# A change to a kernel

A Trainium2 kernel in raw Bass. Each change is traced through the code before it is run; then its result is given, and at the end why.

## The inputs

From the reference program:

~~~python
D_MODEL = 1024
BATCH = 1
SEQ = 256
DEPTH = 1
HEAD_DIM = 64
MOBA_HEADS = 8
SB_HEADS = 8
MOBA_WIDTH = MOBA_HEADS * HEAD_DIM
SB_WIDTH = SB_HEADS * HEAD_DIM
MOBA_BLOCK = 256
MOBA_TOPK = 3
MOBA_Q_CHUNK = 16
SB_Q_BLOCK = 128
MEM_TOKENS = 256
X_HEADS = 4
X_HEAD_DIM = 128
X_WIDTH = X_HEADS * X_HEAD_DIM
D_FF = 4 * D_MODEL
IN_COLS = 3 * MOBA_WIDTH + 3 * SB_WIDTH + 2 * D_MODEL
RMS_EPS = 1e-6
NEG = -1e30
kernel_name = "hybrid_moba_stickbreak_gated_block"
_drawn_inputs = setup_inputs
def setup_inputs(seed: int = 0) -> dict:
    key = jax.random.key(seed)
    ks = jax.random.split(key, 20)
    def w(k, shape, fan_in):
        return jax.random.normal(k, shape, jnp.float32) * (fan_in ** -0.5)
    def gain(k, shape):
        return 1.0 + 0.02 * jax.random.normal(k, shape, jnp.float32)
    L = DEPTH
    return {
        "x": jax.random.normal(ks[0], (BATCH, SEQ, D_MODEL), jnp.float32),
        "mem": jax.random.normal(ks[1], (BATCH, MEM_TOKENS, D_MODEL), jnp.float32),
        "g_mix": gain(ks[2], (L, D_MODEL)),
        "w_in": w(ks[3], (L, D_MODEL, IN_COLS), D_MODEL),
        "w_br_moba": w(ks[4], (L, MOBA_WIDTH, D_MODEL), MOBA_WIDTH),
        "w_br_sb": w(ks[5], (L, SB_WIDTH, D_MODEL), SB_WIDTH),
        "w_out": w(ks[6], (L, D_MODEL, D_MODEL), D_MODEL),
        "g_cross": gain(ks[7], (L, D_MODEL)),
        "g_mem": gain(ks[8], (L, D_MODEL)),
        "w_xq": w(ks[9], (L, D_MODEL, X_WIDTH), D_MODEL),
        "w_xkv": w(ks[10], (L, D_MODEL, 2 * X_WIDTH), D_MODEL),
        "w_xo": w(ks[11], (L, X_WIDTH, D_MODEL), X_WIDTH),
        "g_mlp": gain(ks[12], (L, D_MODEL)),
        "w_up": w(ks[13], (L, D_MODEL, D_FF), D_MODEL),
        "w_down": w(ks[14], (L, D_FF, D_MODEL), D_FF),
        "g_final": gain(ks[15], (D_MODEL,)),
    }
def setup_inputs(seed=0):
    import zlib
    import numpy as np
    out = dict(_drawn_inputs(seed))
    spreads = {}
    factors = {'g_mix': 5.273, 'g_cross': 8.0, 'g_mem': 8.0, 'g_mlp': 9.989, 'g_final': 8.056}
    for name, (base, spread) in spreads.items():
        noise = np.random.default_rng([zlib.crc32(name.encode()), seed]).standard_normal(out[name].shape)
        drawn = base * np.exp(spread * noise) if base else spread * noise
        out[name] = __import__('jax').numpy.asarray(drawn.astype(out[name].dtype))
    for name, factor in factors.items():
        out[name] = (out[name] * factor).astype(out[name].dtype)
    return out
~~~

## The kernel

This version passes the check below. Parts that the changes do not touch are left out, as marked.

~~~python
import concourse.bass as bass
from concourse import mybir
from contextlib import ExitStack
P = 128
def hybrid_layer(nc, x, mem, g_mix, w_in, w_br_moba, w_br_sb, w_out, g_cross, g_mem,
                 w_xq, w_xkv, w_xo, g_mlp, w_up, w_down, g_final, out):
    fp32, f32r = mybir.dt.float32, mybir.dt.float32r
    ACT, ALU = mybir.ActivationFunctionType, mybir.AluOpType
    AX = mybir.AxisListType.X
    SEQ, D = x.shape[1], x.shape[2]
    TOK = SEQ // P
    KT = D // P
    HEADS, DH = 8, 64
    WIDTH = HEADS * DH
    XH, XDH = 4, 128
    XW = XH * XDH
    FF = w_up.shape[2]
    RING, RAW = 4, 2
    CH = 2048
    PAIRS = FF // (2 * P)
    EPS, NEG = 1e-6, -1e30
# ... lines 22 to 25 left out
    stream = []
# ... lines 27 to 30 left out
    GATE0 = len(stream)
# ... lines 32 to 47 left out
    UP0 = len(stream)
    stream += [by_cols(w_up, 0, 8, 0, 256), by_cols(w_up, 0, 8, 256, 256), by_cols(w_down, 0, 2, 0, 1024)]
    LOOP0 = len(stream)
    ITERS = (PAIRS - 2) // 2
    LAST = LOOP0 + 4 * ITERS
# ... lines 53 to 58 left out
    with ctx:
# ... lines 60 to 69 left out
        def sb(name, shape, dt=fp32, over=None):
            return place(name, shape, dt, over)[0]
        def sem(name):
            return ctx.enter_context(nc.semaphore(name))
        raw = sb("raw", [P, RAW, CH])
        w_hi = sb("w_hi", [P, RING, CH], f32r)
        w_lo = sb("w_lo", [P, RING, CH], f32r)
        res = sb("res", [P, TOK, D])
        hT_hi = sb("hT_hi", [P, KT, SEQ], f32r)
        hT_lo = sb("hT_lo", [P, KT, SEQ], f32r)
        mT_hi = sb("mT_hi", [P, KT, SEQ], f32r)
        mT_lo = sb("mT_lo", [P, KT, SEQ], f32r)
        qkT, o = place("qkT", [P, 16, SEQ])
# ... lines 83 to 85 left out
        v_tok, o = place("v_tok", [P, TOK, 2 * WIDTH])
        mkT = sb("mkT", [P, XH, SEQ], over=o)
        mv_tok = sb("mv_tok", [P, TOK, XW], over=o + 4096)
        gfin = sb("gfin", [P, D], over=o)
        gateT, o = place("gateT", [P, 16, SEQ])
        xs = sb("xs", [P, TOK, D], over=o)
        mem_tok = sb("mem_tok", [P, TOK, D], over=o + 8192)
# ... lines 93 to 95 left out
        mo_u = sb("mo_u", [P, 2, 384])
        mo_pT = sb("mo_pT", [P, 2, 384])
        sb_aT = sb("sb_aT", [P, 2, 384])
        sb_t = sb("sb_t", [P, 384])
        sb_sp = sb("sb_sp", [P, 2, 384])
# ... lines 101 to 103 left out
        x_pT = sb("x_pT", [P, XH, 512], over=o + 8192)
        relu = sb("relu", [P, 2, 512], over=o)
        relu2 = sb("relu2", [P, 2, 512], over=o + 4096)
        ident = sb("ident", [P, P])
        neg_tri = sb("neg_tri", [P, P])
# ... lines 109 to 116 stand in the diff
        rstd = sb("rstd", [P, 5, 2])
        mo_max = sb("mo_max", [P, 2])
# ... lines 119 to 124 stand in the diff
        x_sum = sb("x_sum", [P, XH, 2])
        x_rsum = sb("x_rsum", [P, XH, 2])
        assert at[0] <= nc.sbuf_usable_end
        X, MEM, X1, X2, X3 = range(5)
        G_MIX, G_CROSS, G_MEM, G_MLP = range(0, 32, 8)
# ... lines 130 to 136 stand in the diff
        pool_step, dve_step = sem("pool_step"), sem("dve_step")
# ... lines 138 to 144 stand in the diff
        hi_done = {n: sem(f"{s}_hi_done") for n, s in NAMES.items()}
        lo_done = {n: sem(f"{s}_lo_done") for n, s in NAMES.items()}
        qk_evac, v_evac, gate_evac = sem("qk_evac"), sem("v_evac"), sem("gate_evac")
        mo_s, mo_biased, mo_exp, mo_normed = sem("mo_s"), sem("mo_biased"), sem("mo_exp"), sem("mo_normed")
        mo_t, mo_pt, mo_av = sem("mo_t"), sem("mo_pt"), sem("mo_av")
        sb_z, sb_abs, sb_e, sb_ln = sem("sb_z"), sem("sb_abs"), sem("sb_e"), sem("sb_ln")
        sb_raw, sb_c = sem("sb_raw"), sem("sb_c")
        sb_exp, sb_av = sem("sb_exp"), sem("sb_av")
        att_hi, att_lo = sem("att_hi"), sem("att_lo")
        sig_ready = sem("sig_ready")
        mixed, mix_hi, mix_lo = sem("mixed"), sem("mix_hi"), sem("mix_lo")
        x1_ready, x2_ready = sem("x1_ready"), sem("x2_ready")
        mk_evac, mv_evac, xq_evac = sem("mk_evac"), sem("mv_evac"), sem("xq_evac")
        x_s, x_biased, x_exp, x_normed = sem("x_s"), sem("x_biased"), sem("x_exp"), sem("x_normed")
        x_t, x_pt, x_av, xo_hi, xo_lo = sem("x_t"), sem("x_pt"), sem("x_av"), sem("xo_hi"), sem("xo_lo")
        u_relu, u_sq, u_hi, u_lo = sem("u_relu"), sem("u_sq"), sem("u_hi"), sem("u_lo")
        tile_done, x3_ready, fin = sem("tile_done"), sem("x3_ready"), sem("fin")
        block = ctx.enter_context(nc.Block())
        @block.sync
        def _(sp):
            def load(c, src, slot, used=None):
                if used is not None:
                    sp.wait_ge(w_lo_ready, used)
                sp.dma_start(raw[:, slot, :].rearrange("p (k n) -> p k n", k=src.shape[1]), src)\
# ... lines 169 to 176 stand in the diff
            with sp.Fori(0, ITERS) as i:
                for j in range(4):
                    src = (up_cols if j % 2 == 0 else down_rows)(2 * i + (2 + j // 2 if j % 2 == 0 else 1 + j // 2))
                    load(None, src, (LOOP0 + j) % RAW, 4 * i + (LOOP0 + j - RAW + 1))
            load(LAST, by_cols(w_down, 2 * (PAIRS - 1), 2, 0, 1024), LAST % RAW, LAST - RAW + 1)
            sp.wait_ge(x_av, XH)
            sp.dma_start(gfin[:, :], g_final.rearrange("(a d) -> a d", a=1).to_broadcast([P, D])).then_inc(gfin_in, 16)
            for t in range(TOK):
                sp.wait_ge(fin, t + 1)
                sp.dma_start(out[0, t * P:(t + 1) * P, :], xs[:, t, :]).then_inc(stored, 16)
            sp.wait_ge(stored, 16 * TOK)
        @block.gpsimd
        def _(pool):
            steps = [0]
            def step(ins):
                steps[0] += 1
                ins.then_inc(pool_step, 1)
                pool.wait_ge(pool_step, steps[0])
            nc.gpsimd.memset(half[:, :], -0.5).then_inc(half_ready, 1)
            step(nc.gpsimd.memset(ident[:, :], 0.0))
            nc.gpsimd.affine_select(out=ident[:, :], in_=ident[:, :], compare_op=ALU.not_equal, fill=1.0, base=0,
                                    pattern=[[-1, P]], channel_multiplier=1).then_inc(ident_ready, 1)
            def rsqrt(n, t0=0, t1=TOK):
                step(nc.gpsimd.tensor_scalar(var[:, n, t0:t1], stat[:, n, t0:t1], 1.0 / D, EPS, ALU.mult, ALU.add))
                nc.gpsimd.tensor_tensor(rstd[:, n, t0:t1], var[:, n, t0:t1], half[:, t0:t1], ALU.pow)\
                    .then_inc(rstd_ready, 1)
            pool.wait_ge(half_ready, 1)
            pool.wait_ge(sumsq_act, 1)
            pool.wait_ge(sumsq_dve, 1)
            rsqrt(X)
            step(nc.gpsimd.memset(neg_ones[:, :], -1.0))
            nc.gpsimd.affine_select(out=neg_tri[:, :], in_=neg_ones[:, :], compare_op=ALU.is_ge, fill=0.0, base=0,
                                    pattern=[[-1, P]], channel_multiplier=1).then_inc(masks_ready, 1)
# ... lines 210 to 213 left out
            nc.gpsimd.tensor_copy(ident_r[:, :], ident[:, :]).then_inc(masks_ready, 1)
            step(nc.gpsimd.iota(alibi[:, 0, :], pattern=[[1, SEQ]], base=-P, channel_multiplier=-1,
                                allow_small_or_imprecise_dtypes=True))
            for h in range(HEADS - 1, -1, -1):
                step(nc.gpsimd.tensor_scalar(alibi[:, h, :], alibi[:, 0, :], 2.0 ** (-8.0 * (h + 1) / HEADS), 0.0,
                                             ALU.mult, ALU.add))
            for h in range(HEADS):
                last = nc.gpsimd.affine_select(out=alibi[:, h, :], in_=alibi[:, h, :], compare_op=ALU.is_ge, fill=NEG,
                                               base=P, pattern=[[-1, SEQ]], channel_multiplier=1)
                last.then_inc(alibi_ready, 1)
            pool.wait_ge(sumsq_dve, 2)
# ... lines 225 to 234 stand in the diff
            return bank[banks[k // per]][:, SEQ * (k % per):SEQ * (k % per) + SEQ]
        def bank_full(n, k):
            per = T_BANKS[n][1]
            return (k // per + 1) * per
        def flat(t):
            return t.rearrange("p b t -> p (b t)")
        @block.scalar
# ... lines 242 to 248 stand in the diff
                if used is not None:
                    act.wait_ge(w_used, used)
                copy(w_hi[:, slot, :], raw[:, rslot, :], ACT.Copy).then_inc(w_hi_ready, 1)
            def split(c):
                split_hi(c % RING, c % RAW, 16 * (c // RAW + 1), c - RING + 1 if c >= RING else None)
            def high_T(n, k, dst, g):
                act.wait_ge(transposed[n], bank_full(n, k))
# ... lines 256 to 276 stand in the diff
                    split(12)
# ... lines 278 to 299 stand in the diff
                copy(sb_t[:, :], sb_t[:, :], ACT.Ln, bias=1.0).then_inc(sb_ln, 1)
                act.wait_ge(mo_biased, h + 1)
                for q, (a, b) in enumerate(((0, 128), (128, 384))):
# ... lines 303 to 320 stand in the diff
            for n in range(2):
                for b in range(2):
                    s = gateT[:, 8 * b + 4 * n:8 * b + 4 * n + 4, :]
                    copy(s, s, ACT.Sigmoid).then_inc(sig_ready, 1)
                if n == 0:
                    split(24)
            for j in range(4):
                act.wait_ge(mixed, j + 1)
                copy(flat(mixT_hi[:, 2 * j:2 * j + 2, :]), gated_a[:, j % 2, :], ACT.Copy).then_inc(mix_hi, 1)
# ... lines 330 to 334 left out
            act.wait_ge(w_used, MK[1] + 1)
            copy(flat(mkT[:, 2:4, :]), bank[4][:, :], ACT.Copy).then_inc(mk_evac, 1)
# ... lines 337 to 345 left out
            for h in range(XH):
                act.wait_ge(x_biased, h + 1)
                for t in range(TOK):
                    last = copy(x_p[:, h, SEQ * t:SEQ * t + SEQ], bank[h][:, SEQ * t:SEQ * t + SEQ], ACT.Exp,
                                bias=x_bias[:, h, t:t + 1], scale=x_scale[:, t:t + 1],
                                accum_out=x_sum[:, h, t:t + 1])
# ... lines 352 to 358 left out
            for p in range(2):
                act.wait_ge(x_av, 2 * p + 2)
                copy(flat(aT_hi[:, 2 * p:2 * p + 2, :]), bank[p][:, :], ACT.Copy).then_inc(xo_hi, 1)
# ... lines 362 to 366 left out
            def square_relu(b, used, relu_free, mine):
                act.wait_ge(w_used, used)
                if relu_free is not None:
                    act.wait_ge(u_sq, relu_free)
                copy(relu[:, b, :], bank[b][:, :], ACT.Relu).then_inc(u_relu, 1)
                act.wait_ge(u_relu, mine)
                copy(flat(aT_hi[:, 4 + 2 * b:6 + 2 * b, :]), relu[:, b, :], ACT.Square).then_inc(u_hi, 1)
            square_relu(0, UP0 + 1, None, 1)
            square_relu(1, UP0 + 2, None, 2)
            with act.Fori(0, ITERS) as i:
                for j in range(2):
                    for s in (2 * j + 1, 2 * j + 2):
# ... lines 379 to 386 stand in the diff
            def step(ins):
                steps[0] += 1
                ins.then_inc(dve_step, 1)
                dve.wait_ge(dve_step, steps[0])
            sub = ALU.subtract
            def low(dst, whole, high):
                return nc.vector.tensor_tensor(dst, whole, high.bitcast(fp32), sub)
            def split_lo(slot, rslot, hi):
                dve.wait_ge(w_hi_ready, hi)
                low(w_lo[:, slot, :], raw[:, rslot, :], w_hi[:, slot, :]).then_inc(w_lo_ready, 1)
            def split(c):
                split_lo(c % RING, c % RAW, c + 1)
            def low_T(n, k, hi, lo, g):
                dve.wait_ge(hi_done[n], bank_full(n, k))
                nc.vector.scalar_tensor_tensor(lo[:, k, :], t_tile(n, k), gT[:, g + k:g + k + 1],
                                               hi[:, k, :].bitcast(fp32), ALU.mult, sub).then_inc(lo_done[n], 1)
# ... lines 403 to 427 stand in the diff
                    .then_inc(mem_scaled, 1)
            for k in range(KT):
                low_T(MEM, k, mT_hi, mT_lo, G_MEM)
                if k == 3:
# ... lines 432 to 443 stand in the diff
                for q, (a, b, c) in enumerate(((0, 128, 128), (128, 384, 0))):
                    last = nc.vector.tensor_tensor_reduce(out=mo_u[:, h % 2, a:b], in0=bank[MO_S][:, a:b],
                                                          in1=alibi[:, h, c:SEQ], scale=1.0, scalar=-3e38,
# ... lines 447 to 472 stand in the diff
                dve.wait_ge(w_used, BR0 + 2 * n + 1)
                dve.wait_ge(sig_ready, 2 * n + 1)
                if j >= 2:
                    dve.wait_ge(mix_hi, j - 1)
                nc.vector.tensor_tensor(gated_a[:, jj, :], bank[4 * n + jj][:, :], flat(gateT[:, 2 * j:2 * j + 2, :]),
                                        ALU.mult)
                dve.wait_ge(w_used, BR0 + 2 * n + 2)
# ... lines 480 to 484 left out
                dve.wait_ge(mix_hi, j + 1)
                low(flat(mixT_lo[:, 2 * j:2 * j + 2, :]), gated_a[:, jj, :], flat(mixT_hi[:, 2 * j:2 * j + 2, :]))\
                    .then_inc(mix_lo, 1)
                if j == 1:
                    split(25)
# ... lines 490 to 501 stand in the diff
            add_residual(0, OUT0 + 4, (0, 1, 2, 3), x1_ready)
            dve.wait_ge(x1_ready, TOK)
            for t in range(TOK):
                last = sum_squares(xs[:, t, :], res[:, t, :], X1, t)
            last.then_inc(sumsq_dve, 1)
            split(32)
# ... lines 508 to 510 left out
            dve.wait_ge(rstd_ready, 3)
            step(nc.vector.tensor_scalar(x_scale[:, :], rstd[:, X1, :], XDH ** -0.5, None, ALU.mult))
            for h in range(XH):
# ... lines 514 to 516 left out
                nc.vector.scalar_tensor_tensor(x_bias[:, h, :], x_max[:, h, :], -1.0, x_scale[:, :], ALU.mult,
                                               ALU.mult).then_inc(x_biased, 1)
            split(34)
            for h in range(XH):
                dve.wait_ge(x_exp, h + 1)
                step(nc.vector.reciprocal(x_rsum[:, h, :], x_sum[:, h, :]))
                for t in range(TOK):
                    s = x_p[:, h, SEQ * t:SEQ * t + SEQ]
                    last = nc.vector.tensor_scalar(s, s, x_rsum[:, h, t:t + 1], None, ALU.mult)
# ... lines 526 to 541 left out
            for t in range(TOK):
                last = sum_squares(xs[:, t, :], res[:, t, :], X2, t)
# ... lines 544 to 546 left out
            def square_low(b, n):
                dve.wait_ge(u_relu, n)
                nc.vector.tensor_tensor(relu2[:, b, :], relu[:, b, :], relu[:, b, :], ALU.mult).then_inc(u_sq, 1)
# ... lines 550 to 553 left out
            square_low(0, 1)
            square_low(1, 2)
            with dve.Fori(0, ITERS) as i:
                for j in range(2):
                    for s in (2 * j + 1, 2 * j + 2):
# ... lines 559 to 584 stand in the diff
                for k, m in order:
                    if kt_wait and m == 0:
                        kt_wait(k)
                    at_ = k * cols + m * P
                    wh, wl = w_hi[:, slot, at_:at_ + P], w_lo[:, slot, at_:at_ + P]
                    first = k == 0 and (m == 0 or not kt_wait)
                    for n, (w, v) in enumerate(((wh, xh), (wh, xl), (wl, xh))):
                        last = mm(outs[m], w, v[:, k0 + k, :], start=first and n == 0, stop=k == nk - 1 and n == 2,
                                  skip_group_check=bool(kt_wait))
                last.then_inc(w_used, 1)
            def weights_move(slot, xh, xl, k0, nk, outs, used, start, stop, tiles=False):
# ... lines 596 to 609 stand in the diff
            def transpose_stream(n, src, before=None):
                for k in range(KT):
                    if before:
                        before(k)
                    for t in range(TOK):
# ... lines 615 to 631 stand in the diff
                    c = 8 + 2 * b + j
                    weights_move(c % RING, hT_hi, hT_lo, 4 * j, 4, [[bank[2 * b]], [bank[2 * b + 1]]], c + 1,
# ... lines 634 to 650 stand in the diff
                z = bank[SB_Z[h % 2]]
                if h >= 2:
                    pe.wait_ge(sb_exp, h - 1)
                mm(z[:, 0:256], k[:, 0:P], q, start=True, stop=False, skip_group_check=True)
                mm(z[:, 256:384], k[:, P:SEQ], q[:, P:SEQ], start=False, stop=False, skip_group_check=True)
                if h == 0:
# ... lines 657 to 675 stand in the diff
                        mm(z[:, 256:384], neg_tri[:, :], sp_[:, 256:384], start=False, stop=True,
                           skip_group_check=True).then_inc(sb_c, 1)
                        pe.wait_ge(mo_normed, h + 1)
# ... lines 679 to 687 stand in the diff
                for b, (o, a_, done) in enumerate(((bank[MO_O], mo_pT, mo_av), (bank[SB_O], sb_aT, sb_av))):
                    if b == 1:
                        pe.wait_ge(sb_exp, h + 1)
                    v0 = b * WIDTH + DH * h
                    a_ = a_[:, h % 2, :]
                    mm(o[r, 0:256], v_tok[:, 0, v0:v0 + DH], a_[:, 0:256], start=True, stop=False)
                    mm(o[r, 128:256], v_tok[:, 1, v0:v0 + DH], a_[:, 256:384], start=False, stop=True)\
                        .then_inc(done, 1)
            pe.wait_ge(gate_evac, 8)
# ... lines 697 to 699 left out
            for n in range(2):
                for b in range(2):
                    c = BR0 + 2 * n + b
                    o = 4 * n + 2 * b
                    if c == BR0 + 1:
                        pe.wait_ge(mo_pt, HEADS)
                    if c == BR0 + 2:
                        pe.wait_ge(sb_exp, HEADS)
# ... lines 708 to 725 left out
            for h in range(XH):
                pe.wait_ge(xq_evac, h // 2 + 1)
                for t in range(TOK):
                    last = mm(bank[h][:, SEQ * t:SEQ * t + SEQ], xqT[:, h, t * P:(t + 1) * P], mkT[:, h, :],
# ... lines 730 to 732 left out
            for h in range(XH):
# ... lines 734 to 737 left out
                for kt in range(2):
                    for t in range(TOK):
                        last = tr(b_[:, SEQ * kt + P * t:SEQ * kt + P * t + P],
                                  x_p[:, h, SEQ * t + P * kt:SEQ * t + P * kt + P], ident[:, :])
                last.then_inc(x_t, 1)
            pe.wait_ge(mv_evac, TOK)
            for h in range(XH):
                pe.wait_ge(x_pt, h + 1)
                for kt in range(2):
                    last = mm(bank[h // 2][:, SEQ * (h % 2):SEQ * (h % 2) + SEQ], mv_tok[:, kt, XDH * h:XDH * h + XDH],
                              x_pT[:, h, SEQ * kt:SEQ * kt + SEQ], start=kt == 0, stop=kt == 1)
                last.then_inc(x_av, 1)
# ... lines 750 to 753 left out
            pe.wait_ge(x2_ready, TOK)
            transpose_stream(X2, res)
            def up(b, slot, used, relus, kt_wait=None):
                if relus is not None:
                    pe.wait_ge(u_relu, relus)
                weights_T(slot, hT_hi, hT_lo, 0, KT, halves(b), used, kt_wait)
# ... lines 760 to 767 stand in the diff
                for j in range(2):
                    c = LOOP0 + 2 * j
                    up(j, c % RING, 4 * i + (c + 1), 2 * i + (j + 1))
                    down(1 - j, (c + 1) % RING, 4 * i + (c + 2), 2 * i + (j + 2))
            down((PAIRS - 1) % 2, LAST % RING, LAST + 1, PAIRS, stop=True)
_INS = ['x', 'mem', 'g_mix', 'w_in', 'w_br_moba', 'w_br_sb', 'w_out', 'g_cross', 'g_mem', 'w_xq', 'w_xkv', 'w_xo',
# ... lines 774 to 788 left out
~~~

## The check

Each version is built for the chip and then run in the instruction-level simulator with its race detector on. The run must end, and the outputs must be finite and agree with the reference within bounds. A version can fail by a data race, a semaphore race, a deadlock, NaN or inf, wrong values, a read of memory that it has not written, or a refusal by the build. The simulator fills memory that was never written with NaN and refuses most reads of bytes that still belong to an earlier tile.

## Change 1, to the kernel above

~~~diff
--- before.py
+++ after.py
@@ -109,8 +109,11 @@
         neg_ones = sb("neg_ones", [P, P])
         ident_r = sb("ident_r", [P, P], f32r)
         future_r = sb("future_r", [P, 2, P], f32r)
-        g_rows = sb("g_rows", [32, P])
+        g_mix_rows = sb("g_mix_rows", [8, P])
+        g_rows = sb("g_rows", [24, P])
         gT = sb("gT", [P, 32])
+        rstd_diag = sb("rstd_diag", [P, SEQ])
+        rstd_row = sb("rstd_row", [P, 2, SEQ])
         half = sb("half", [P, 2])
         stat = sb("stat", [P, 5, 2])
         var = sb("var", [P, 5, 2])
@@ -119,6 +122,7 @@
         mo_nmax = sb("mo_nmax", [P, 2])
         mo_sum = sb("mo_sum", [P, 2])
         mo_rsum = sb("mo_rsum", [P, 2])
+        x3_ms = sb("x3_ms", [P, TOK, 2])
         x_scale = sb("x_scale", [P, 2])
         x_max = sb("x_max", [P, XH, 2])
         x_bias = sb("x_bias", [P, XH, 2])
@@ -130,7 +134,10 @@
         bank = [ctx.enter_context(nc.psum_tensor(f"bank{i}", [P, 512], fp32))[:, :] for i in range(8)]
         MO_S, MO_PT, SB_Z, MO_O, SB_O = 2, 3, (4, 5), 6, 7
         x_in = [sem(f"x_in{t}") for t in range(TOK)]
-        g_in, mem_in, gfin_in = sem("g_in"), sem("mem_in"), sem("gfin_in")
+        g_mix_in, g_in, first_in, first_hi, first_lo = (sem(n) for n in ("g_mix_in", "g_in", "first_in", "first_hi",
+                                                                         "first_lo"))
+        diag_ready, row_done, row_ready = sem("diag_ready"), sem("row_done"), sem("row_ready")
+        mem_in, gfin_in = sem("mem_in"), sem("gfin_in")
         raw_in = [sem(f"raw_in{s}") for s in range(RAW)]
         stored = sem("stored")
         ident_ready, masks_ready, alibi_ready = sem("ident_ready"), sem("masks_ready"), sem("alibi_ready")
@@ -138,7 +145,7 @@
         w_hi_ready, w_lo_ready, w_used = sem("w_hi_ready"), sem("w_lo_ready"), sem("w_used")
         half_ready, sumsq_act, sumsq_dve = sem("half_ready"), sem("sumsq_act"), sem("sumsq_dve")
         rstd_ready = sem("rstd_ready")
-        xs_act, xs_dve, mem_scaled = sem("xs_act"), sem("xs_dve"), sem("mem_scaled")
+        mem_scaled = sem("mem_scaled")
         gT_done, gT_ready = sem("gT_done"), sem("gT_ready")
         NAMES = {X: "x", MEM: "mem", X1: "x1", X2: "x2"}
         transposed = {n: sem(f"{s}_transposed") for n, s in NAMES.items()}
@@ -169,8 +176,10 @@
                     .then_inc(raw_in[slot], 16)
             for t in range(TOK):
                 sp.dma_start(res[:, t, :], x[0, t * P:(t + 1) * P, :]).then_inc(x_in[t], 16)
-            for c in range(RAW):
-                load(c, stream[c], c)
+            first = raw[:, 0, :].rearrange("p (k n) -> p k n", k=KT)
+            sp.dma_start(first[:, 0:4, :], stream[0][:, 0:4, :]).then_inc(first_in, 16)
+            sp.dma_start(first[:, 4:8, :], stream[0][:, 4:8, :]).then_inc(raw_in[0], 16)
+            load(1, stream[1], 1)
             sp.dma_start(mem_tok[:, :, :], mem[0, :, :].rearrange("(t p) d -> p t d", p=P)).then_inc(mem_in, 16)
             for c in range(RAW, LOOP0):
                 load(c, stream[c], c % RAW, c - RAW + 1)
@@ -225,10 +234,12 @@
             rsqrt(MEM)
             pool.wait_ge(sumsq_dve, 3)
             rsqrt(X1)
-            pool.wait_ge(sumsq_act, 2)
-            rsqrt(X3, 0, 1)
-            pool.wait_ge(sumsq_dve, 4)
-            rsqrt(X3, 1, 2)
+            for t in range(TOK):
+                pool.wait_ge(sumsq_act, 2 * t + 3)
+                step(nc.gpsimd.tensor_scalar(var[:, X3, t:t + 1], x3_ms[:, t, 0:1], x3_ms[:, t, 1:2], EPS, ALU.add,
+                                             ALU.add))
+                nc.gpsimd.tensor_tensor(rstd[:, X3, t:t + 1], var[:, X3, t:t + 1], half[:, 0:1], ALU.pow)\
+                    .then_inc(rstd_ready, 1)
         T_BANKS = {X: (range(8), 1), MEM: ((4, 5, 6, 7), 2), X1: ((0, 1, 2, 3), 2), X2: ((0, 1, 7, 4), 2)}
         def t_tile(n, k):
             banks, per = T_BANKS[n]
@@ -242,7 +253,8 @@
         def _(act):
             copy = nc.scalar.activation
             nc.scalar.preload_act_table_set("natural_log_exp_and_others")
-            for j, g in enumerate((g_mix, g_cross, g_mem, g_mlp)):
+            act.dma_start(g_mix_rows[:, :], g_mix[0, :].rearrange("(k p) -> k p", p=P)).then_inc(g_mix_in, 16)
+            for j, g in enumerate((g_cross, g_mem, g_mlp)):
                 act.dma_start(g_rows[8 * j:8 * j + 8, :], g[0, :].rearrange("(k p) -> k p", p=P)).then_inc(g_in, 16)
             def split_hi(slot, rslot, arrived, used=None):
                 act.wait_ge(raw_in[rslot], arrived)
@@ -256,21 +268,20 @@
                 copy(dst[:, k, :], t_tile(n, k), ACT.Copy, scale=gT[:, g + k:g + k + 1]).then_inc(hi_done[n], 1)
             act.wait_ge(x_in[0], 16)
             copy(xs[:, 0, :], res[:, 0, :], ACT.Square, accum_out=stat[:, X, 0:1]).then_inc(sumsq_act, 1)
-            act.wait_ge(rstd_ready, 1)
-            copy(xs[:, 0, :], res[:, 0, :], ACT.Copy, scale=rstd[:, X, 0:1]).then_inc(xs_act, 1)
             act.wait_ge(gT_ready, 1)
             for k in range(KT):
                 high_T(X, k, hT_hi, G_MIX)
-                if k == 3:
-                    split(0)
+                if k == 2:
+                    act.wait_ge(first_in, 16)
+                    copy(w_hi[:, 0, 0:CH // 2], raw[:, 0, 0:CH // 2], ACT.Copy).then_inc(first_hi, 1)
+            act.wait_ge(raw_in[0], 16)
+            copy(w_hi[:, 0, CH // 2:CH], raw[:, 0, CH // 2:CH], ACT.Copy).then_inc(w_hi_ready, 1)
             for c in range(1, RING):
                 split(c)
             with act.Fori(0, 2) as i:
                 for j in range(4):
-                    act.wait_ge(w_used, 4 * i + (j + 1))
-                    copy(flat(qkT[:, bass.ds(8 * i + 2 * j, 2), :]), bank[j][:, :], ACT.Copy,
-                         scale=DH ** -0.5 if j < 2 else 1.0).then_inc(qk_evac, 1)
-                    split_hi(j, j % 2, 32 * i + 16 * (j // 2 + 3))
+                    split_hi(j, j % 2, 32 * i + 16 * (j // 2 + 3), 4 * i + (j + 1))
+            act.wait_ge(gT_ready, 2)
             for k in range(KT):
                 high_T(MEM, k, mT_hi, G_MEM)
                 if k == 3:
@@ -278,22 +289,19 @@
             for b in range(2):
                 act.wait_ge(w_used, 10 + 2 * b)
                 for t in range(TOK):
-                    copy(v_tok[:, t, b * WIDTH:(b + 1) * WIDTH], bank[2 * b + t][:, :], ACT.Copy).then_inc(v_evac, 1)
+                    copy(v_tok[:, t, b * WIDTH:(b + 1) * WIDTH], bank[2 * b + t][:, :], ACT.Copy,
+                         scale=rstd[:, X, t:t + 1]).then_inc(v_evac, 1)
                 split(13 + b)
-            def evac_gate(g):
-                act.wait_ge(w_used, GATE0 + g + 1)
-                copy(flat(gateT[:, 2 * g:2 * g + 2, :]), bank[g % 2][:, :], ACT.Copy).then_inc(gate_evac, 1)
             def att_high(p):
                 act.wait_ge(mo_av, 2 * p + 2)
                 copy(aT_hi[:, p, :], bank[MO_O][:, 0:SEQ], ACT.Copy).then_inc(att_hi, 1)
                 act.wait_ge(sb_av, 2 * p + 2)
                 copy(aT_hi[:, 4 + p, :], bank[SB_O][:, 0:SEQ], ACT.Copy).then_inc(att_hi, 1)
-            for h in range(HEADS):
-                z = bank[SB_Z[h % 2]][:, 0:384]
+            def softplus_exp(h):
                 act.wait_ge(sb_z, h + 1)
                 if h:
                     act.wait_ge(sb_raw, h)
-                copy(sb_t[:, :], z, ACT.Abs).then_inc(sb_abs, 1)
+                copy(sb_t[:, :], bank[SB_Z[h % 2]][:, 0:384], ACT.Abs).then_inc(sb_abs, 1)
                 act.wait_ge(sb_abs, h + 1)
                 copy(sb_t[:, :], sb_t[:, :], ACT.Exp, scale=-1.0).then_inc(sb_e, 1)
                 act.wait_ge(sb_e, h + 1)
@@ -303,18 +311,18 @@
                     last = copy(mo_u[:, h % 2, a:b], mo_u[:, h % 2, a:b], ACT.Exp, bias=mo_nmax[:, q:q + 1],
                                 accum_out=mo_sum[:, q:q + 1])
                 last.then_inc(mo_exp, 1)
-                if h:
-                    evac_gate(h - 1)
-                split(GATE0 + h + 3)
-                if h >= 2 and h % 2 == 0:
-                    att_high(h // 2 - 1)
+            split(15)
+            softplus_exp(0)
+            for h in range(HEADS):
                 act.wait_ge(sb_c, h + 1)
                 if h >= 2:
                     act.wait_ge(sb_av, h - 1)
-                copy(sb_aT[:, h % 2, :], z, ACT.Exp).then_inc(sb_exp, 1)
-            evac_gate(7)
-            att_high(3)
-            split(23)
+                copy(sb_aT[:, h % 2, :], bank[SB_Z[h % 2]][:, 0:384], ACT.Exp).then_inc(sb_exp, 1)
+                if h + 1 < HEADS:
+                    softplus_exp(h + 1)
+                split(GATE0 + h + 4)
+                if h % 2:
+                    att_high(h // 2)
             act.wait_ge(w_used, MK[0] + 1)
             copy(flat(mkT[:, 0:2, :]), bank[0][:, :], ACT.Copy).then_inc(mk_evac, 1)
             act.wait_ge(gate_evac, 8)
@@ -379,8 +387,11 @@
                         c = LOOP0 + s
                         split_hi(c % RING, c % RAW, 32 * i + 16 * (c // RAW + 1), 4 * i + (c - RING + 1))
                     square_relu(j, 4 * i + (LOOP0 + 2 * j + 1), 2 * i + (j + 1), 2 * i + (j + 3))
-            act.wait_ge(x3_ready, 1)
-            copy(xs[:, 0, :], res[:, 0, :], ACT.Square, accum_out=stat[:, X3, 0:1]).then_inc(sumsq_act, 1)
+            for t in range(TOK):
+                for c in range(2):
+                    act.wait_ge(x3_ready, 2 * t + c + 1)
+                    copy((relu, relu2)[t][:, c, :], res[:, t, 512 * c:512 * c + 512], ACT.Square, scale=D ** -0.5,
+                         accum_out=x3_ms[:, t, c:c + 1]).then_inc(sumsq_act, 1)
         @block.vector
         def _(dve):
             steps = [0]
@@ -403,25 +414,44 @@
             def sum_squares(scratch, src, n, t):
                 return nc.vector.tensor_tensor_reduce(out=scratch, in0=src, in1=src, scale=1.0, scalar=0.0,
                                                       op0=ALU.mult, op1=ALU.add, accum_out=stat[:, n, t:t + 1])
+            dve.wait_ge(gT_done, 1)
+            nc.vector.tensor_copy(gT[:, 0:8], bank[7][:, 256:264]).then_inc(gT_ready, 1)
             dve.wait_ge(x_in[1], 16)
             sum_squares(xs[:, 1, :], res[:, 1, :], X, 1).then_inc(sumsq_dve, 1)
-            dve.wait_ge(gT_done, 1)
-            nc.vector.tensor_copy(gT[:, :], bank[7][:, 256:288]).then_inc(gT_ready, 1)
-            dve.wait_ge(rstd_ready, 1)
-            nc.vector.tensor_scalar(xs[:, 1, :], res[:, 1, :], rstd[:, X, 1:2], None, ALU.mult).then_inc(xs_dve, 1)
             for k in range(KT):
                 low_T(X, k, hT_hi, hT_lo, G_MIX)
-                if k == 3:
-                    split(0)
+                if k == 2:
+                    dve.wait_ge(first_hi, 1)
+                    low(w_lo[:, 0, 0:CH // 2], raw[:, 0, 0:CH // 2], w_hi[:, 0, 0:CH // 2]).then_inc(first_lo, 1)
+            dve.wait_ge(w_hi_ready, 1)
+            low(w_lo[:, 0, CH // 2:CH], raw[:, 0, CH // 2:CH], w_hi[:, 0, CH // 2:CH]).then_inc(w_lo_ready, 1)
+            dve.wait_ge(rstd_ready, 1)
+            dve.wait_ge(ident_ready, 1)
+            for t in range(TOK):
+                last = nc.vector.tensor_scalar(rstd_diag[:, t * P:(t + 1) * P], ident[:, :], rstd[:, X, t:t + 1], -1.0,
+                                               ALU.mult, ALU.mult)
+            last.then_inc(diag_ready, 1)
             for c in range(1, RING):
                 split(c)
+                if c == 1:
+                    dve.wait_ge(row_done, 1)
+                    for j in range(2):
+                        last = nc.vector.tensor_copy(rstd_row[:, j, :], bank[6][:, 0:SEQ])
+                    last.then_inc(row_ready, 1)
             dve.wait_ge(mem_in, 16)
             for t in range(TOK):
                 last = sum_squares(xs[:, t, :], mem_tok[:, t, :], MEM, t)
             last.then_inc(sumsq_dve, 1)
+            dve.wait_ge(row_ready, 1)
             with dve.Fori(0, 2) as i:
                 for j in range(4):
+                    dve.wait_ge(w_used, 4 * i + (j + 1))
+                    nc.vector.scalar_tensor_tensor(flat(qkT[:, bass.ds(8 * i + 2 * j, 2), :]), bank[j][:, :],
+                                                   DH ** -0.5 if j < 2 else 1.0, flat(rstd_row[:, :, :]),
+                                                   ALU.mult, ALU.mult).then_inc(qk_evac, 1)
                     split_lo(j, j % 2, 4 * i + (j + 5))
+            dve.wait_ge(gT_done, 2)
+            nc.vector.tensor_copy(gT[:, 8:32], bank[4][:, 0:24]).then_inc(gT_ready, 1)
             dve.wait_ge(rstd_ready, 2)
             for t in range(TOK):
                 nc.vector.tensor_scalar(mem_tok[:, t, :], mem_tok[:, t, :], rstd[:, MEM, t:t + 1], None, ALU.mult)\
@@ -432,12 +462,12 @@
                     split(12)
             split(13)
             split(14)
+            split(15)
             def att_low(p):
                 for b, o in enumerate((MO_O, SB_O)):
                     dve.wait_ge(att_hi, 2 * p + b + 1)
                     low(aT_lo[:, 4 * b + p, :], bank[o][:, 0:SEQ], aT_hi[:, 4 * b + p, :]).then_inc(att_lo, 1)
-            dve.wait_ge(alibi_ready, HEADS)
-            for h in range(HEADS):
+            def scores(h):
                 dve.wait_ge(mo_s, h + 1)
                 if h >= 2:
                     dve.wait_ge(mo_t, h - 1)
@@ -447,26 +477,32 @@
                                                           op0=ALU.add, op1=ALU.max, accum_out=mo_max[:, q:q + 1])
                 step(last)
                 nc.vector.tensor_scalar(mo_nmax[:, :], mo_max[:, :], -1.0, None, ALU.mult).then_inc(mo_biased, 1)
+                dve.wait_ge(sb_ln, h + 1)
+                if h >= 2:
+                    dve.wait_ge(sb_c, h - 1)
+                nc.vector.scalar_tensor_tensor(sb_sp[:, h % 2, :], bank[SB_Z[h % 2]][:, 0:384], 0.0, sb_t[:, :],
+                                               ALU.max, ALU.add).then_inc(sb_raw, 1)
                 dve.wait_ge(mo_exp, h + 1)
                 step(nc.vector.reciprocal(mo_rsum[:, :], mo_sum[:, :]))
                 for q, (a, b) in enumerate(((0, 128), (128, 384))):
                     last = nc.vector.tensor_scalar(mo_u[:, h % 2, a:b], mo_u[:, h % 2, a:b], mo_rsum[:, q:q + 1], None,
                                                    ALU.mult)
                 last.then_inc(mo_normed, 1)
-                dve.wait_ge(sb_ln, h + 1)
-                if h >= 2:
-                    dve.wait_ge(sb_c, h - 1)
-                nc.vector.scalar_tensor_tensor(sb_sp[:, h % 2, :], bank[SB_Z[h % 2]][:, 0:384], 0.0, sb_t[:, :],
-                                               ALU.max, ALU.add).then_inc(sb_raw, 1)
+            dve.wait_ge(alibi_ready, HEADS)
+            scores(0)
+            for h in range(HEADS):
                 dve.wait_ge(mo_t, h + 1)
                 if h >= 2:
                     dve.wait_ge(mo_av, h - 1)
                 nc.vector.tensor_copy(mo_pT[:, h % 2, :], bank[MO_PT][:, 0:384]).then_inc(mo_pt, 1)
-                split(GATE0 + h + 3)
-                if h >= 2 and h % 2 == 0:
-                    att_low(h // 2 - 1)
-            att_low(3)
-            split(23)
+                if h + 1 < HEADS:
+                    scores(h + 1)
+                dve.wait_ge(w_used, GATE0 + h + 1)
+                nc.vector.tensor_tensor(flat(gateT[:, 2 * h:2 * h + 2, :]), bank[h % 2][:, :],
+                                        flat(rstd_row[:, :, :]), ALU.mult).then_inc(gate_evac, 1)
+                split(GATE0 + h + 4)
+                if h % 2:
+                    att_low(h // 2)
             split(24)
             for j in range(4):
                 n, jj = j // 2, j % 2
@@ -490,12 +526,13 @@
                     split(26)
             for c in range(27, 32):
                 split(c)
-            def wait_tile(t, n, used):
-                dve.wait_ge(*((tile_done, n + 1) if t == 0 else (w_used, used)))
+            def wait_tile(t, c, n, used):
+                i = 2 * t + c
+                dve.wait_ge(*((tile_done, 3 * n + i + 1) if i < 3 else (w_used, used)))
             def add_residual(n, used, banks, done):
                 for t in range(TOK):
-                    wait_tile(t, n, used)
                     for c in range(2):
+                        wait_tile(t, c, n, used)
                         s = res[:, t, 512 * c:512 * c + 512]
                         last = nc.vector.tensor_tensor(s, bank[banks[2 * t + c]][:, :], s, ALU.add)
                     last.then_inc(done, 1)
@@ -559,26 +596,34 @@
                         c = LOOP0 + s
                         split_lo(c % RING, c % RAW, 4 * i + (c + 1))
                     square_low(j, 2 * i + (j + 3))
-            for t in range(TOK):
-                wait_tile(t, 2, LAST + 1)
-                for c in range(2):
-                    s = res[:, t, 512 * c:512 * c + 512]
-                    last = nc.vector.scalar_tensor_tensor(s, bank[(2, 3, 5, 6)[2 * t + c]][:, :],
-                                                          rstd[:, X2, t:t + 1], s, ALU.mult, ALU.add)
-                last.then_inc(x3_ready, 1)
-            dve.wait_ge(x3_ready, TOK)
-            sum_squares(xs[:, 1, :], res[:, 1, :], X3, 1).then_inc(sumsq_dve, 1)
+            def x3(t, c):
+                wait_tile(t, c, 2, LAST + 1)
+                s = res[:, t, 512 * c:512 * c + 512]
+                nc.vector.scalar_tensor_tensor(s, bank[(2, 3, 5, 6)[2 * t + c]][:, :], rstd[:, X2, t:t + 1], s,
+                                               ALU.mult, ALU.add).then_inc(x3_ready, 1)
+            def gain(t):
+                dve.wait_ge(x3_ready, TOK * (t + 1))
+                step(nc.vector.tensor_tensor(xs[:, t, :], res[:, t, :], gfin[:, :], ALU.mult))
+            def normed(t):
+                dve.wait_ge(rstd_ready, 4 + t)
+                nc.vector.tensor_scalar(xs[:, t, :], xs[:, t, :], rstd[:, X3, t:t + 1], None, ALU.mult)\
+                    .then_inc(fin, 1)
+            x3(0, 0)
+            x3(0, 1)
             dve.wait_ge(gfin_in, 16)
-            for t in range(TOK):
-                dve.wait_ge(rstd_ready, 4 + t)
-                nc.vector.scalar_tensor_tensor(xs[:, t, :], res[:, t, :], rstd[:, X3, t:t + 1], gfin[:, :], ALU.mult,
-                                               ALU.mult).then_inc(fin, 1)
+            gain(0)
+            x3(1, 0)
+            x3(1, 1)
+            normed(0)
+            gain(1)
+            normed(1)
         @block.tensor
         def _(pe):
             mm, tr = nc.tensor.matmul, nc.tensor.transpose
             def weights_T(slot, xh, xl, k0, nk, outs, used, kt_wait=None):
                 cols = CH // nk
-                pe.wait_ge(w_lo_ready, used)
+                if used is not None:
+                    pe.wait_ge(w_lo_ready, used)
                 order = [(k, m) for m in range(len(outs)) for k in range(nk)]
                 if kt_wait:
                     order = [(k, m) for k in range(nk) for m in range(len(outs))]
@@ -596,14 +641,15 @@
                 cols = CH // nk
                 pe.wait_ge(w_lo_ready, used)
                 for t in range(TOK):
-                    for k in range(nk):
-                        sh, sl = xh[:, k0 + k, t * P:(t + 1) * P], xl[:, k0 + k, t * P:(t + 1) * P]
-                        for n, (s, w) in enumerate(((sh, w_hi), (sh, w_lo), (sl, w_hi))):
-                            for c in range(cols // 512):
-                                last = mm(outs[t][c], s, w[:, slot, k * cols + 512 * c:k * cols + 512 * c + 512],
-                                          start=start and k == 0 and n == 0, stop=stop and k == nk - 1 and n == 2)
-                    if tiles and t == 0:
-                        last.then_inc(tile_done, 1)
+                    for cs in ([[0], [1]] if tiles else [range(cols // 512)]):
+                        for k in range(nk):
+                            sh, sl = xh[:, k0 + k, t * P:(t + 1) * P], xl[:, k0 + k, t * P:(t + 1) * P]
+                            for n, (s, w) in enumerate(((sh, w_hi), (sh, w_lo), (sl, w_hi))):
+                                for c in cs:
+                                    last = mm(outs[t][c], s, w[:, slot, k * cols + 512 * c:k * cols + 512 * c + 512],
+                                              start=start and k == 0 and n == 0, stop=stop and k == nk - 1 and n == 2)
+                        if tiles and (t, cs) != (TOK - 1, [1]):
+                            last.then_inc(tile_done, 1)
                 last.then_inc(w_used, 1)
             def halves(b):
                 return [bank[b][:, 0:SEQ], bank[b][:, SEQ:2 * SEQ]]
@@ -615,17 +661,33 @@
                         last = tr(t_tile(n, k)[:, t * P:(t + 1) * P], src[:, t, k * P:(k + 1) * P], ident[:, :])
                     last.then_inc(transposed[n], 1)
             pe.wait_ge(ident_ready, 1)
-            pe.wait_ge(g_in, 64)
-            tr(bank[7][:, 256:288], g_rows[:, :], ident[0:32, 0:32]).then_inc(gT_done, 1)
-            pe.wait_ge(xs_act, 1)
-            pe.wait_ge(xs_dve, 1)
-            transpose_stream(X, xs, lambda k: pe.wait_ge(gT_ready, 1) if k == KT - 1 else None)
+            pe.wait_ge(g_mix_in, 16)
+            tr(bank[7][:, 256:264], g_mix_rows[:, :], ident[0:8, 0:8]).then_inc(gT_done, 1)
+            for t in range(TOK):
+                pe.wait_ge(x_in[t], 16)
+                for k in range(KT):
+                    if k == KT - 1 and t == 0:
+                        pe.wait_ge(gT_ready, 1)
+                    last = tr(t_tile(X, k)[:, t * P:(t + 1) * P], res[:, t, k * P:(k + 1) * P], ident[:, :])
+                    if t == TOK - 1:
+                        last.then_inc(transposed[X], 1)
+            def first_tiles(k):
+                pe.wait_ge(lo_done[X], k + 1)
+                if k == KT // 2:
+                    pe.wait_ge(w_lo_ready, 1)
             for j in range(4):
-                weights_T(j, hT_hi, hT_lo, 0, KT, halves(j), j + 1,
-                          (lambda k: pe.wait_ge(lo_done[X], k + 1)) if j == 0 else None)
+                pe.wait_ge(*((first_lo, 1) if j == 0 else (w_lo_ready, j + 1)))
+                weights_T(j, hT_hi, hT_lo, 0, KT, halves(j), None, first_tiles if j == 0 else None)
+                if j == 0:
+                    pe.wait_ge(diag_ready, 1)
+                    pe.wait_ge(masks_ready, 1)
+                    mm(bank[6][:, 0:SEQ], neg_ones[:, :], rstd_diag[:, :], start=True, stop=True).then_inc(row_done, 1)
             for j in range(4):
                 pe.wait_ge(qk_evac, j + 1)
                 weights_T(j, hT_hi, hT_lo, 0, KT, halves(j), 4 + j + 1)
+            pe.wait_ge(g_in, 48)
+            pe.wait_ge(lo_done[X], KT)
+            tr(bank[4][:, 0:24], g_rows[:, :], ident[0:24, 0:24]).then_inc(gT_done, 1)
             for b in range(2):
                 pe.wait_ge(qk_evac, 4 + 2 * b + 2)
                 for j in range(2):
@@ -634,17 +696,13 @@
                                  j == 0, j == 1)
                     if c == 8:
                         pe.wait_ge(mem_scaled, TOK)
-                        transpose_stream(MEM, mem_tok, lambda k: pe.wait_ge(lo_done[X], KT) if k == 0 else None)
-            pe.wait_ge(lo_done[MEM], KT)
-            for h in range(HEADS):
-                c = GATE0 + h
+                        transpose_stream(MEM, mem_tok, lambda k: pe.wait_ge(gT_ready, 2) if k == 0 else None)
+            def scores(h):
                 r = slice(DH * (h % 2), DH * (h % 2) + DH)
                 q, k = qkT[r, h // 2, :], qkT[r, 4 + h // 2, :]
                 s = bank[MO_S]
                 if h:
                     pe.wait_ge(mo_biased, h)
-                else:
-                    pe.wait_ge(v_evac, 4)
                 mm(s[:, 0:128], q[:, 0:P], k[:, 0:P], start=True, stop=True)
                 mm(s[:, 128:384], q[:, P:SEQ], k, start=True, stop=True).then_inc(mo_s, 1)
                 q, k = qkT[r, 8 + h // 2, :], qkT[r, 12 + h // 2, :]
@@ -657,19 +715,24 @@
                     pe.wait_ge(masks_ready, 2)
                 mm(z[:, 0:384].rearrange("p (b q) -> p b q", b=3)[:, 0:3:2, :], ident_r[:, :], future_r[:, :, :],
                    start=False, stop=False, skip_group_check=True).then_inc(sb_z, 1)
+            pe.wait_ge(lo_done[MEM], KT)
+            pe.wait_ge(v_evac, 4)
+            scores(0)
+            for h in range(HEADS):
+                c = GATE0 + h
                 if h >= 2:
                     pe.wait_ge(gate_evac, h - 1)
-                g = halves(h % 2)
                 pe.wait_ge(w_lo_ready, c + 1)
                 for m in range(2):
                     for kk in range(KT):
                         a = kk * 256 + m * P
                         wh, wl = w_hi[:, c % RING, a:a + P], w_lo[:, c % RING, a:a + P]
                         for n, (w, v) in enumerate(((wh, hT_hi), (wh, hT_lo), (wl, hT_hi))):
-                            last = mm(g[m], w, v[:, kk, :], start=kk == 0 and n == 0, stop=kk == KT - 1 and n == 2)
+                            last = mm(halves(h % 2)[m], w, v[:, kk, :], start=kk == 0 and n == 0,
+                                      stop=kk == KT - 1 and n == 2)
                     if m == 0:
+                        z, sp_ = bank[SB_Z[h % 2]], sb_sp[:, h % 2, :]
                         pe.wait_ge(sb_raw, h + 1)
-                        sp_ = sb_sp[:, h % 2, :]
                         mm(z[:, 0:256], neg_tri[:, :], sp_[:, 0:256], start=False, stop=False, skip_group_check=True)
                         mm(z[:, 128:256], neg_ones[:, :], sp_[:, 256:384], start=False, stop=False,
                            skip_group_check=True)
@@ -679,9 +742,12 @@
                         if h:
                             pe.wait_ge(mo_pt, h)
                         for j in range(3):
-                            last = tr(bank[MO_PT][:, P * j:P * j + P], mo_u[:, h % 2, P * j:P * j + P], ident[:, :])
-                        last.then_inc(mo_t, 1)
+                            t = tr(bank[MO_PT][:, P * j:P * j + P], mo_u[:, h % 2, P * j:P * j + P], ident[:, :])
+                        t.then_inc(mo_t, 1)
+                        if h + 1 < HEADS:
+                            scores(h + 1)
                 last.then_inc(w_used, 1)
+                r = slice(DH * (h % 2), DH * (h % 2) + DH)
                 pe.wait_ge(mo_pt, h + 1)
                 if h >= 2 and h % 2 == 0:
                     pe.wait_ge(att_lo, h)
@@ -760,8 +826,7 @@
             def down(b, slot, used, lows, start=False, stop=False):
                 pe.wait_ge(u_lo, lows)
                 weights_move(slot, aT_hi, aT_lo, 4 + 2 * b, 2, acc, used, start, stop, tiles=stop)
-            pe.wait_ge(lo_done[X2], KT)
-            up(0, UP0 % RING, UP0 + 1, None)
+            up(0, UP0 % RING, UP0 + 1, None, lambda k: pe.wait_ge(lo_done[X2], max(k + 1, 2)))
             up(1, (UP0 + 1) % RING, UP0 + 2, None)
             down(0, (UP0 + 2) % RING, UP0 + 3, 1, start=True)
             with pe.Fori(0, ITERS) as i:
~~~

### Trace

1. Hunks in order.
- Buffers: `g_mix_rows` [8,P], `g_rows` cut to 24 rows, `rstd_diag`, `rstd_row`, `x3_ms`; new semaphores; `xs_act`, `xs_dve` gone.
- SP: chunk 0 arrives as two half DMAs (`first_in`, `raw_in[0]`).
- Pool: X3 statistics from `x3_ms` on `sumsq_act`.
- ACT: `g_mix` DMA apart; no scaled `xs`; split chunk 0; V scaled by `rstd`; head loop rotated through `softplus_exp`; four final Squares into `relu`/`relu2`.
- DVE: two `gT` copies, diagonal, row copy in bank 6, QK and gate evacuation, `scores`, `wait_tile` per half, new tail.
- PE: transposes of `res`, row matmul, second `gT` transpose in bank 4, rotated scores, tiles per column half, `up(0)` with a per-k wait.

2. Chunk 0. Layout (k n) with n=256: k 0:4 is columns 0:1024, the half that `first_in` covers. ACT: `first_in` 16, then `first_hi`; `raw_in[0]` 16, then `w_hi_ready` 1. DVE follows both, ending in `first_lo` and `w_lo_ready` 1. PE begins at `first_lo` and adds `w_lo_ready, 1` at k=4, column 1024. Can chunk 2 overwrite slot 0 too early? Its load waits `w_lo_ready` 1, given after both DVE reads; `split(2)` waits 16*(2//2+1)=32, which is 16+16. Counts agree.

3. Transposes of `res`. PE waits `x_in[t]`; `transposed[X]` rises only at t=1, in k order. The mix gains sit in bank 7, 256:264; k=7 at t=0 waits `gT_ready` 1 before bank 7 is written. DVE writes `gT` and later reads it in `low_T`; `hi_done` stands between, and ACT gave it after `gT_ready`. That also covers the VectorE warning in the Trainium skill that a same-engine read-after-write needs a semaphore.

4. The scaling. hT now holds x·g without rstd. The diagonal is ident·rstd·(-1); with `neg_ones` stationary each output row is the sum of (-1)(-rstd), so rstd by token on every partition. Is `neg_ones` ready? `masks_ready` 1 follows its stepped memset. Is bank 6 free? `first_tiles` reached `lo_done[X]` 8. DVE copies after `row_done` and waits on `row_ready` before using the row. Q and K use [channel, token] and the row; V is [token, column] and uses `rstd[:, X, t:t+1]`; gates use the row before Sigmoid. All consumers of X's hT are covered. ACT has lost its own `rstd_ready` wait: its `gT_ready` 2 comes from DVE after `dve.wait_ge(rstd_ready, 1)`, so the V scale is ordered.

5. QK loop on DVE. i=0, j=0: `w_used` 1, bank 0 into qkT 0:2, `qk_evac` 1, then `split_lo(0, 0, 5)`. ACT makes chunk 4 after `w_used` 1; PE's chunk 4 wants `qk_evac` 1 and `w_lo_ready` 5. i=0, j=3: `w_used` 4, qkT 6:8. i=1, j=3: `w_used` 8, qkT 14:16, chunk 11 with high count 12. DVE blocks on `row_done` after `split(1)`, but that needs only chunk 0 and the diagonal, both earlier. The operation has one PSUM input and one SBUF tensor input, which is legal.

6. Second gain transpose. PE puts 24 columns in bank 4 after `g_in` 48 and `lo_done[X]`; rows 0:8 cross, 8:16 mem, 16:24 mlp land in gT 8:32, matching `G_CROSS`=8, `G_MEM`=16, `G_MLP`=24. MEM transposes wait `gT_ready` 2, which also follows the bank 6 row copy. ACT reads gains for MEM after its own wait on 2.

7. `xs` reuse. ACT wrote xs[:,0] in Square; DVE's MEM sum writes it after `rstd_ready` 1, which required `sumsq_act` 1. Gate evacuation later writes gateT over `xs` and `mem_tok`: PE's transposes precede `w_used` 13 in PE order, and `rstd_ready` 2 closed the DVE scratch.

8. Head loop, with GATE0=12 as the old split numbers imply. h=0: PE `scores(0)` after `v_evac` 4; gate half 0; `sb_raw` 1 comes from DVE after `sb_ln` 1, which ACT gives before it waits `mo_biased` 1, given earlier by DVE. PE gives `sb_c` 1, then `mo_normed` 1, `mo_t` 1, `scores(1)`. ACT: `sb_exp` 1, `softplus_exp(1)` with `sb_raw` 1, then `split(16)` with `w_used` 13. DVE: `mo_pt` 1, `scores(1)`, then `w_used` 13, `gate_evac` 1, split 16. PE's half 1 waits on nothing of these, so 13 arrives.
h=2: PE `gate_evac` 1, `sb_raw` 3, `scores(3)` needs `sb_exp` 2; AV needs `att_lo` 2. DVE's `att_low(0)` at h=1 needs `att_high(0)`, which needs `sb_av` 2 from PE h=1. No cycle.
h=7: no `scores(8)`; `w_used` 20, split 23, `att_high(3)`. Splits then run 15, 16..23, 24 without a gap on both engines.

9. Hazards in that rotation. Is `mo_sum` overwritten under the reciprocal? ACT's next Exp waits `mo_biased` h+2, after a stepped reciprocal. `sb_t` is protected by `sb_raw`; `sb_sp` by `sb_c, h-1`; the z bank by `sb_exp`; `MO_S` by `mo_biased`; `mo_u` by `mo_t`. Does `last` still name the gate matmul? Transposes now bind `t`, and m=1 rebinds `last` afterwards. Gates alternate banks 0 and 1, and z alternates 4 and 5.

10. Tiles. With nk=2, cs runs [0],[1]; three `tile_done` per call, the fourth half ends in `w_used`. n=0 waits 1,2,3; n=2 waits 7,8,9 then `LAST + 1`. The `OUT` and `XO` calls are left out; the old one-per-call counts say they pass the flag once each. DVE reads only a finished bank, since each half is one bank.

11. `up(0)` waits `max(k+1, 2)`. X2's tiles 0 and 1 share bank 0, so both are consumed before the first start clears it. k=7 reaches 8 before `up(1)` touches bank 1. m=1 carries no start, but m=0's start cleared the whole bank's bits, and k runs outermost, so it overwrites then adds.

12. Tail. `x3_ready` runs 1..4; ACT's Squares raise `sumsq_act` from 1 to 5; Pool waits 3 and 5, giving `rstd_ready` 4 and 5. The D**-0.5 scale makes the pair sum to the mean square. DVE does x3(0,·), gain(0), x3(1,·), normed(0), gain(1), normed(1); normed(0) needs only ACT's first two Squares. Are `relu` and `relu2` free? Their DVE readers precede `u_lo`, the last down, and so `x3_ready`. Their base `o` may be set in left-out lines 101–103; whether it is apart from `xs` is not printed. `res` is only read by `gain` and by ACT's Squares, and `gain` is stepped before `normed`.

13. Space grows by about 3.6 KB per partition; the total cannot be formed with placements left out.

14. Weighing: no printed line leaves an access open. The riskiest new access is the DVE/PE use of bank 6 for the rstd row, closed by `pe.wait_ge(lo_done[X], k + 1)` up to 8 and by `row_done`. The remaining doubts are the unseen placement of `relu` and the unseen space total. The forecast is a pass.

Verdict before the run: it passes the check (chance of passing: 87 in 100).

### Result

The version passed the check.

## Why change 1 passed

A near version failed with a data race:

~~~text
PsumBankConflict: PSUM bank conflict (core 0): PE WRITE(bank0) and the earlier DVE READ(bank0) both use PSUM bank 0, partitions 0-31, and nothing orders them: the earlier instruction is DVE instruction #239 and engine PE is only synchronized with DVE instructions through #238.
[cut]
~~~

From that version to this one:

~~~diff
--- before.py
+++ after.py
@@ -146,5 +146,5 @@
         half_ready, sumsq_act, sumsq_dve = sem("half_ready"), sem("sumsq_act"), sem("sumsq_dve")
         rstd_ready = sem("rstd_ready")
-        xs_act, xs_dve, mem_scaled = sem("xs_act"), sem("xs_dve"), sem("mem_scaled")
+        mem_scaled = sem("mem_scaled")
         gT_done, gT_ready = sem("gT_done"), sem("gT_ready")
         NAMES = {X: "x", MEM: "mem", X1: "x1", X2: "x2"}
@@ -391,5 +391,5 @@
                 for c in range(2):
                     act.wait_ge(x3_ready, 2 * t + c + 1)
-                    copy(relu[:, c, :], res[:, t, 512 * c:512 * c + 512], ACT.Square, scale=D ** -0.5,
+                    copy((relu, relu2)[t][:, c, :], res[:, t, 512 * c:512 * c + 512], ACT.Square, scale=D ** -0.5,
                          accum_out=x3_ms[:, t, c:c + 1]).then_inc(sumsq_act, 1)
         @block.vector
@@ -827,5 +827,5 @@
                 pe.wait_ge(u_lo, lows)
                 weights_move(slot, aT_hi, aT_lo, 4 + 2 * b, 2, acc, used, start, stop, tiles=stop)
-            up(0, UP0 % RING, UP0 + 1, None, lambda k: pe.wait_ge(lo_done[X2], k + 1))
+            up(0, UP0 % RING, UP0 + 1, None, lambda k: pe.wait_ge(lo_done[X2], max(k + 1, 2)))
             up(1, (UP0 + 1) % RING, UP0 + 2, None)
             down(0, (UP0 + 2) % RING, UP0 + 3, 1, start=True)
~~~

The most breakable place is the start of the MLP. The old `pe.wait_ge(lo_done[X2], KT)` waited for all eight X2 tiles; now `up(0, ...)` starts while DVE may still be reading transposed tiles from PSUM.

`T_BANKS` gives `X2: ((0, 1, 7, 4), 2)`, two tiles per bank, so tiles 0 and 1 share bank 0. `up(0)` writes `halves(0)`, also bank 0, and its first matmul carries `start`.

The near version waited `lo_done[X2], k + 1`, which is 1 at k=0. Only tile 0's `low_T` was then known to be finished; tile 1's could still be reading bank 0. The message reports this clash: "PE WRITE(bank0)" against "DVE READ(bank0)", with PE synchronized only through #238 and the read being #239. It names no source line, so #239 is likely tile 1's `low_T`.

`max(k + 1, 2)` makes the first wait 2, so both bank 0 readers on DVE are done. ACT's readers are done too, since `low_T` waits on `hi_done`. After the transposes, bank 1 is next written by `up(1)`, after the k=7 wait reached 8.

The deciding rule is in the message and on the PSUM page: two engines on one bank and quadrant must be ordered, even at different columns. By that page the near version could collide on the chip (not run).

The trace in hindsight. The forecast was right. Step 11 decided it: it named the shared bank 0, the wait of 2 and the 8 reached before `up(1)`; the near version's message bears out the first two.

Step 5 is false in one word. It says `row_done` "needs only chunk 0 and the diagonal", but PE also runs `pe.wait_ge(masks_ready, 1)` before the row matmul. Pool gives that after `rsqrt(X)` and depends on nothing DVE does later, so no deadlock follows.

Step 14 ranked bank 6 as the riskiest access; the near run failed in bank 0.

Steps 8, 10 and 12 leaned on unprinted lines for `GATE0`, the other `tiles` calls and the base of `relu`. The pass settles those, and step 13's space total.

To carry over. When one wait for all tiles is replaced by a wait per tile, check how many tiles share a PSUM bank and quadrant with the first write: the first wait must cover every reader of that bank and quadrant, whatever its columns.
